# A change to a kernel

A Trainium2 kernel in Tile for eight cores. Each change is traced through the code before it is run; then its result is given, and at the end why.

## The inputs

From the reference program:

~~~python
D_MODEL = 1024
BATCH = 1
SEQ = 1024
DEPTH = 2
RMS_EPS = 1e-5
CONV_WIDTH = 4
MLSTM_HEADS = 4
MLSTM_DH = D_MODEL // (2 * MLSTM_HEADS)
MLSTM_W = MLSTM_HEADS * MLSTM_DH
MLSTM_CHUNK = 64
DIFF_HEADS = 4
DIFF_DH = D_MODEL // (4 * DIFF_HEADS)
DIFF_DV = 2 * DIFF_DH
DIFF_QK_W = DIFF_HEADS * DIFF_DH
DIFF_W = DIFF_HEADS * DIFF_DV
Q_BLOCK = 128
AB_SPLITS = (2 * MLSTM_W, MLSTM_W, MLSTM_W, MLSTM_HEADS, MLSTM_HEADS,
             2 * DIFF_QK_W, 2 * DIFF_QK_W, DIFF_W)
AB_IN = sum(AB_SPLITS)
AB_OUT_IN = MLSTM_W + DIFF_W
SSM_INNER = 2 * D_MODEL
SSM_HEADDIM = 64
SSM_HEADS = SSM_INNER // SSM_HEADDIM
SSM_STATE = 128
SSM_GROUPS = 8
SSM_HPG = SSM_HEADS // SSM_GROUPS
SSM_CONV_CH = SSM_INNER + 2 * SSM_GROUPS * SSM_STATE
SSM_IN = SSM_INNER + SSM_CONV_CH + SSM_HEADS
SSM_CHUNK = 64
D_FF = 4 * D_MODEL
kernel_name = "hybrid_mlstm_diffattn_mamba2"
~~~

The reference program's inputs, by name, type and shape, before any split over the cores:

~~~text
x: bfloat16 [1, 1024, 1024]
norm_mix_g: bfloat16 [2, 1024]
norm_mlp_g: bfloat16 [2, 1024]
ab_w_in: bfloat16 [1, 1024, 3592]
ab_conv_w: bfloat16 [1, 4, 1024]
ab_conv_b: bfloat16 [1, 1024]
ab_i_bias: bfloat16 [1, 4]
ab_f_bias: bfloat16 [1, 4]
ab_mnorm_g: bfloat16 [1, 512]
ab_lam_q1: bfloat16 [1, 64]
ab_lam_k1: bfloat16 [1, 64]
ab_lam_q2: bfloat16 [1, 64]
ab_lam_k2: bfloat16 [1, 64]
ab_dnorm_g: bfloat16 [1, 512]
ab_w_out: bfloat16 [1, 1024, 1024]
ssm_w_in: bfloat16 [1, 1024, 6176]
ssm_conv_w: bfloat16 [1, 4, 4096]
ssm_conv_b: bfloat16 [1, 4096]
ssm_dt_bias: bfloat16 [1, 32]
ssm_a_log: bfloat16 [1, 32]
ssm_d: bfloat16 [1, 32]
ssm_norm_g: bfloat16 [1, 2048]
ssm_w_out: bfloat16 [1, 2048, 1024]
mlp_w1: bfloat16 [2, 1024, 4096]
mlp_w2: bfloat16 [2, 4096, 1024]
final_g: bfloat16 [1024]
~~~

## The kernel

This version passes the check below. Parts that the changes do not touch are left out, as marked.

~~~python
import math
import ml_dtypes
import numpy as np
from concourse import bass, mybir
P = 128
BF = mybir.dt.bfloat16
F32 = mybir.dt.float32
A = mybir.ActivationFunctionType
O = mybir.AluOpType
AX = mybir.AxisListType
D = 1024
HT = 512
EPS = 1e-5
LAM_INIT = 0.8 - 0.6 * math.exp(-0.3 * 0)
# ... lines 15 to 17 left out
LN_SET = "natural_log_exp_and_others"
# ... lines 19 to 21 left out
def _tables():
    i = np.arange(P)
    ident = np.eye(P)
    upper = (i[:, None] <= i[None, :]).astype(np.float64)
# ... lines 26 to 28 left out
    square = np.concatenate([ident, upper, lower_strict, future, ones], axis=1)
    alibi = np.zeros((8, 2, D))
    pos = np.arange(D)
# ... lines 32 to 40 left out
class Net:
    def __init__(self, tc, ins, outs):
        self.tc, self.nc, self.ins, self.out = tc, tc.nc, ins, outs[0]
    def ps(self, dtype=F32, free=512):
        return self.psum.tile([P, free], dtype, name="ps", tag="ps", bufs=self.banks[0])
    def pj(self, dtype=F32, free=512):
        return self.psum.tile([P, free], dtype, name="pj", tag="pj", bufs=self.banks[1])
    def mm(self, out, lhsT, rhs, start, stop):
        return self.nc.tensor.matmul(out, lhsT, rhs, start=start, stop=stop)
    def pn(self):
        return self.psum.tile([P, 512], F32, name="pn", tag="pn", bufs=self.banks[2])
    def banked(self, name, ps, pj, pn=0):
        self.banks = (ps, pj, pn)
        return self.tc.tile_pool(name=name, bufs=1, space=bass.MemoryType.PSUM, reuse_waits="tile")
    def after(self, inst, prev, sync=False):
        if inst is None or prev is None:
# ... lines 57 to 59 left out
        self.tc.add_manual_dep(
            get(inst), get(prev).name, mybir.DependencyInfo(kind, mybir.DependencyReason.DATA),
            reason="issue order")
    def log1p_exp(self, out, x):
        nc = self.nc
        nc.scalar.preload_act_table_set(LN_SET)
        nc.scalar.activation(out, x, A.Exp)
        nc.scalar.activation(out, out, A.Ln, bias=self.one)
    def load_inputs(self):
        nc, ins, cst = self.nc, self.ins, self.cst
# ... lines 70 to 74 left out
        self.gx = self.mx.tile([8, P], BF, name="gx")
        nc.scalar.dma_start(out=self.gx[:], in_=ins["norm_mix_g"][0, :].rearrange("(r c) -> r c", c=P))
        nc.scalar.preload_act_table_set(LN_SET)
        early = self.mx.tile([20, P], BF, name="early")
        self.xa = []
        for i in range(4):
            t = self.wk.tile([P, D], BF, name=f"xa{i}", tag=f"pb{i % 2}", bufs=2)
            nc.sync.dma_start(out=t[:], in_=ins["x"][0, P * i:P * i + P, :])
            self.xa.append(t)
        self.xo = self.mx.tile([P, D], BF, name="xo")
        for half in range(2):
            nc.sync.dma_start(
                out=self.xo[64 * half:64 * half + 64, :],
                in_=ins["x"][0, bass.ds(pid * 64 + HT * half, 64), :],
            )
        self.ident, self.upper, self.lstrict, self.future, self.ones = (
            sq[:, P * j:P * (j + 1)] for j in range(5)
        )
        late = cst.tile([P, P], BF, name="late")
        nc.gpsimd.memset(late[:], 0.0)
        hs = bass.ds(h4 * P, P)
# ... lines 96 to 102 stand in the diff
        nc.sync.dma_start(out=wab[:, :, 384:512], in_=src[:, :, bass.ds(h4 * P + 1536, P)])
        for j in (2, 0, 1):
            nc.sync.dma_start(out=wab[:, :, P * j:P * j + P], in_=src[:, :, bass.ds(base + 512 * j, P)])
        self.wab = wab
        self.wgate = self.mx.tile([P, 8, 2], BF, name="wgate")
        s = nc.sync
        s.dma_start(out=early[R_MQ:R_MQ + 4, :], in_=ins["ab_conv_w"][0, :, hs])
        s.dma_start(out=early[R_MK:R_MK + 4, :], in_=ins["ab_conv_w"][0, :, bass.ds(h4 * P + 512, P)])
        bcast(s, 0, ins["ab_i_bias"][0:1, :], 4)
        bcast(s, 4, ins["ab_f_bias"][0:1, :], 4)
# ... lines 113 to 118 left out
        self.raw = [self.mx.tile([P, 3 + D], BF, name=f"raw{j}") for j in range(2)]
        self.qk = [self.mx.tile([P, D], BF, name=f"qk{j}") for j in range(2)]
        self.QA = [self.qk[0], self.raw[0]]
        self.KA = [self.qk[1], self.raw[1]]
        alibi = nc.inline_tensor(al_np.reshape(16, D), name="tab_alibi")
        for m in range(2):
            s.dma_start(out=self.KA[m][64:66, 0:D], in_=alibi[bass.ds(pid * 2, 2), :])
        lam4 = self.mx.tile([P, 4, 64], BF, name="lam4")
        for j, n in enumerate(("ab_lam_q1", "ab_lam_k1", "ab_lam_q2", "ab_lam_k2")):
            s.dma_start(out=lam4[:, j, :], in_=ins[n][0:1, :].broadcast_to([P, 64]))
# ... lines 129 to 132 left out
    def late_loads(self):
        nc, ins, late, pid, s = self.nc, self.ins, self.late, self.pid, self.nc.sync
# ... lines 135 to 138 left out
        def bcast(c0, src_ap, n):
            self.after(s.dma_start(out=self.small[:, c0:c0 + n], in_=src_ap.broadcast_to([P, n])), g)
# ... lines 141 to 168 left out
    def load_ring(self, src, n, first=0):
        out = []
        for k in range(first, first + n):
            t = self.wpool.tile([P, D], BF, name="wr", tag="wr")
# ... lines 173 to 175 left out
    def prep(self):
        nc, cst, wk = self.nc, self.cst, self.wk
# ... lines 178 to 187 left out
        pw = self.pj()
        for _ in range(6):
            self.mm(pw[:], self.ident, self.one_row[:], True, True)
        pg = self.ps(BF, D)
# ... lines 192 to 194 left out
        self.hs0 = self.mx.tile([P, 8, 64], BF, name="hs0")
        self.h0 = self.ev0
        xs = self.xa + [self.xo]
        st = cst.tile([P, 5, 2], F32, name="st0")
        xns = {}
        def stat(i):
            xn = wk.tile([P, D], BF, name="xn", tag="dT", bufs=2)
            nc.scalar.activation(xn[:], xs[i][:], A.Square, accum_out=st[:, i, 0:1])
            nc.scalar.activation(st[:, i, 1:2], st[:, i, 0:1], A.Ln, scale=1.0 / D, bias=self.eps)
            xns[i] = xn
        def scale(i):
            nc.scalar.activation(st[:, i, 1:2], st[:, i, 1:2], A.Exp, scale=-0.5)
            nc.vector.tensor_scalar(xns[i][:], xs[i][:], st[:, i, 1:2], None, op0=O.mult)
        def turn(i):
            pt = self.ps(BF, D)
            for k in range(8):
                nc.tensor.transpose(pt[:, P * k:P * k + P], xns[i][:, P * k:P * k + P], self.ident)
            p3 = pt[:].rearrange("p (k t) -> p k t", k=8)
            if i < 4:
                h0a = self.ev0[0][:].rearrange("p k r t -> p k (r t)")
                nc.vector.tensor_tensor(h0a[:, :, P * i:P * i + P], p3,
                                        gcol[:].unsqueeze(2).broadcast_to([P, 8, P]), op=O.mult)
            else:
                nc.vector.tensor_tensor(self.hs0[:], p3[:, :, 64:128],
                                        gcol[:].unsqueeze(2).broadcast_to([P, 8, 64]), op=O.mult)
        stat(0)
        scale(0)
        for i in range(1, 5):
            stat(i)
            scale(i)
# ... lines 225 to 230 stand in the diff
        nc.gpsimd.tensor_copy(self.f_ones[:], self.ones)
        self.f_ident = cst.tile([P, P], F32, name="f_ident")
        nc.gpsimd.tensor_copy(self.f_ident[:], self.ident)
        self.f_lstrict = cst.tile([P, P], F32, name="f_lstrict")
        nc.gpsimd.tensor_copy(self.f_lstrict[:], self.lstrict)
        self.ecols = cst.tile([P, 20], F32, name="ecols")
        self.xres = [cst.tile([P, 8, 64], BF, name=f"xr0_{h}") for h in range(2)]
        self.late_loads()
    def early_cols(self):
        nc = self.nc
        pr = self.pj(BF, D)
        nc.tensor.transpose(pr[:, 0:20], self.early[:], self.ident[0:20, 0:20])
        nc.vector.tensor_copy(self.ecols[:], pr[:, 0:20])
        self.scale_w1(0, range(8), nc.gpsimd)
    def own_rows(self):
        nc = self.nc
        px = self.pj(BF, D)
        for k in range(8):
            nc.tensor.transpose(px[:, P * k:P * k + P], self.xo[:, P * k:P * k + P], self.ident)
        p3 = px[:].rearrange("p (k t) -> p k t", k=8)
        for h in range(2):
            nc.scalar.copy(self.xres[h][:], p3[:, :, 64 * h:64 * h + 64])
    def late_prep(self):
        nc = self.nc
        pr = self.ps(BF, D)
        nc.tensor.transpose(pr[:, 0:P], self.late[:], self.ident)
        self.lcols = self.cst.tile([P, P], F32, name="lcols")
        nc.vector.tensor_copy(self.lcols[:], pr[:, 0:P])
    def col(self, r):
        return self.ecols[:, r:r + 1] if r < L0 else self.lcols[:, r - L0:r - L0 + 1]
    def scale_w1(self, l, ks, eng):
        for k in ks:
            eng.tensor_scalar(
                self.w1[l][:, k, :], self.w1[l][:, k, :],
                self.col((R_GM0, R_GM1)[l] + k), None, op0=O.mult)
# ... lines 266 to 279 left out
    def project(self, ev, wt, c0):
        ps = self.pj()
        for k in range(8):
            self.mm(ps[:], wt[:, k, c0:c0 + P], self.rhs(ev, k), k == 0, k == 7)
        return ps
    def mlstm_setup(self):
        nc, pool = self.nc, self.mx
        h4 = self.pid % 4
        nc.vector.tensor_copy(self.wgate[:, :, 0:1], self.wab[:, :, bass.ds(h4 + 512, 1)])
        nc.vector.tensor_copy(self.wgate[:, :, 1:2], self.wab[:, :, bass.ds(h4 + 516, 1)])
        nc.vector.tensor_copy(self.wab[:, :, 512:514], self.wgate[:])
        nc.vector.memset(self.raw[0][:, 0:3], 0.0)
        nc.vector.memset(self.raw[1][:, 0:3], 0.0)
        nc.vector.memset(self.vext[:, :, 128:129], 1.0)
        nc.vector.memset(self.pre[:, 0:1], 0.0)
    def mlstm_setup2(self):
        nc, pool = self.nc, self.mx
# ... lines 297 to 303 left out
    def m_values(self, hf, st, b):
        nc, wk = self.nc, self.wk
        ev = self.h0[hf]
        nb = 4 * hf
        if b == 0:
            st["og", hf] = wk.tile([P, 4, P], F32, name="og", tag="th", bufs=2)
        pv = self.pj()
        for k in range(8):
            self.mm(pv[:, 0:258], ev[:, k, 2 * b:2 * b + 2, :].rearrange("p r t -> p (r t)"),
                    self.wab[:, k, 256:514], k == 0, k == 7)
        nc.vector.tensor_copy(st["G"][:, :, nb + b:nb + b + 1], pv[:, 256:258].unsqueeze(2))
        nc.vector.tensor_copy(self.vext[:, nb + b, 0:128], pv[:, 0:128])
        nc.scalar.copy(st["og", hf][:, b, :], pv[:, 128:256])
    def s8(self, st, name):
        st[name] = self.wk.tile([P, 8], F32, name=name, tag=f"{name}8")
        return st[name]
    def m_gate1(self, st):
        nc = self.nc
        G = st["G"]
        f1 = self.s8(st, "f1")
        nc.vector.tensor_scalar(f1[:], G[:, 1, :], self.gb[:, 1:2], None, op0=O.add)
        na = self.s8(st, "na")
        nc.vector.scalar_tensor_tensor(na[:], f1[:], -1.0, f1[:], op0=O.mult, op1=O.min)
        nc.scalar.activation(na[:], na[:], A.Exp)
        nc.scalar.activation(na[:], na[:], A.Ln, bias=self.one)
        lf = self.s8(st, "lf")
        nc.vector.scalar_tensor_tensor(lf[:], f1[:], 0.0, na[:], op0=O.min, op1=O.subtract)
        nc.vector.tensor_tensor_scan(self.pre[:, 1:9], lf[:], self.zero.broadcast_to([P, 8]),
                                     self.pre[:, 0:1], op0=O.add, op1=O.add)
    def m_gate2(self, st):
        nc, wk = self.nc, self.wk
        pF = self.ps()
        self.mm(pF[:, 0:8], self.f_upper[:], st["lf"][:], True, False)
        self.mm(pF[:, 0:8], self.f_ones[:], self.pre[:, 0:8], False, True)
        F = self.s8(st, "F")
        nc.vector.tensor_copy(F[:], pF[:, 0:8])
        nc.vector.scalar_tensor_tensor(self.u[:], st["G"][:, 0, :], self.gb[:, 0:1], F[:], op0=O.add, op1=O.subtract)
        for hf in range(2):
            st["du", hf] = du = wk.tile([P, 4, P], F32, name="du", tag="du", bufs=2)
            for b in range(4):
                c = 4 * hf + b
                nc.vector.tensor_scalar(du[:, b, :], self.f_ident[:], self.u[:, c:c + 1], None, op0=O.mult)
        nc.vector.tensor_scalar(self.ub[:], self.u[:], LN_SCALE, None, op0=O.add)
    def m_gate3(self, hf, st):
        nc = self.nc
        pU = self.ps()
        self.mm(pU[:], self.f_ones[:], st["du", hf][:].rearrange("p b t -> p (b t)"), True, True)
        init = 0.0 if hf == 0 else self.Mb[0][:, 511:512]
        nc.vector.tensor_tensor_scan(self.Mb[hf][:], pU[:], self.zero.broadcast_to([P, HT]), init,
                                     op0=O.max, op1=O.max)
    def m_diag(self, hf, st):
        nc, wk = self.nc, self.wk
        u = self.u[:, 4 * hf:4 * hf + 4]
        dd = wk.tile([P, 4, P], F32, name="dd", tag="du", bufs=2)
        Mb3 = self.Mb[hf][:].rearrange("p (b t) -> p b t", b=4)
        nc.vector.tensor_tensor(dd[:], Mb3, u.unsqueeze(2).broadcast_to([P, 4, P]), op=O.subtract)
        nc.vector.tensor_scalar(dd[:], dd[:], 0.0, None, op0=O.max)
        st["ed", hf] = ed = wk.tile([P, 4, P], BF, name="ed", tag=f"ed{hf}")
# ... lines 362 to 377 stand in the diff
        nc = self.nc
# ... lines 379 to 385 stand in the diff
        self.nc.scalar.copy(self.raw[qi][:, 3 + t0:3 + t0 + HT], ps[:])
    def m_conv(self, hf, qi):
        nc = self.nc
        t0 = HT * hf
        pc = self.pj()
        for j in range(4):
            self.mm(pc[:], self.mdiag[:, 4 * qi + j, :], self.raw[qi][:, t0 + j:t0 + j + HT], j == 0, False)
        self.mm(pc[:], self.mdiag[:, 8 + qi, :], self.one_row[:], False, True)
# ... lines 394 to 419 stand in the diff
        ss = wk.tile([P, 4], F32, name="ss", tag=f"ss{hf}")
        junk = wk.tile([P, P], BF, name="jk", tag="jk")
        st["m", hf] = m = wk.tile([P, 4], F32, name="m", tag=f"m{hf}")
        den = wk.tile([P, 4], F32, name="den", tag=f"den{hf}")
        for b in range(4):
            dst = pN[b // 2][:, 129 * (b % 2):129 * (b % 2) + 129]
            for j in range(nb + b + 1):
                self.mm(dst, st["PT", hf][j][:, P * b:P * b + P], self.vext[:, j, :], j == 0, j == nb + b)
            if b % 2:
                i = b // 2
                for c in (b - 1, b):
                    nc.scalar.activation(junk[:], pN[i][:, 129 * (c % 2):129 * (c % 2) + 128], A.Square,
# ... lines 432 to 437 stand in the diff
        nc.vector.tensor_tensor(m[:], m[:], ss[:], op=O.add)
    def m_out(self, hf, st):
        nc = self.nc
        m = st["m", hf]
        nc.scalar.activation(m[:], m[:], A.Ln, scale=1.0 / P)
        nc.scalar.activation(m[:], m[:], A.Exp, scale=-0.5)
        hm = self.wk.tile([P, 4, P], BF, name="hm", tag="hm")
        pT = self.ps(BF, D)
        for b in range(4):
            src = st["pN", hf][b // 2][:, 129 * (b % 2):129 * (b % 2) + 128]
            nc.vector.scalar_tensor_tensor(hm[:, b, :], src, m[:, b:b + 1], st["go", hf][:, b, :],
                                           op0=O.mult, op1=O.mult)
        for b in range(4):
            nc.tensor.transpose(pT[:, P * b:P * b + P], hm[:, b, :], self.ident)
        nc.scalar.activation(self.mo[hf][:], pT[:, 0:HT], A.Copy, scale=self.col(R_MG))
    def mlstm_arm(self):
        st = {}
        self.nc.scalar.preload_act_table_set(LN_SET)
        st["G"] = self.wk.tile([P, 2, 8], F32, name="G", tag="G8")
# ... lines 457 to 462 left out
            self.m_values(1, st, b)
        self.m_gate1(st)
        self.m_proj(0, 0)
        self.nc.scalar.preload_act_table_set(EXP_SET)
        self.m_gate2(st)
        self.m_proj(0, 1)
        self.m_sig(0, st)
        self.m_sig(1, st)
        self.m_conv(0, 0)
        self.m_gate3(0, st)
# ... lines 473 to 504 stand in the diff
        nc.vector.tensor_tensor(pr[:, 0, :], self.lam4[:, 0, :], self.lam4[:, 1, :], op=O.mult)
        nc.vector.tensor_tensor(pr[:, 1, :], self.lam4[:, 2, :], self.lam4[:, 3, :], op=O.mult)
        s2 = pool.tile([P, 2], F32, name="lams2")
        nc.vector.tensor_reduce(s2[:], pr[:], axis=AX.X, op=O.add)
        nc.scalar.activation(s2[:], s2[:], A.Exp)
        self.nlam = pool.tile([P, 1], F32, name="nlam")
        nc.vector.tensor_tensor(self.nlam[:], s2[:, 1:2], s2[:, 0:1], op=O.subtract)
        nc.vector.tensor_scalar(self.nlam[:], self.nlam[:], -LAM_INIT, None, op0=O.add)
    def d_proj(self, hf, qi):
        nc = self.nc
        t0 = HT * hf
        dst = (self.QA, self.KA)[qi]
        ps = self.project(self.h0[hf], self.wab, P * qi)
        nc.scalar.copy(dst[0][0:64, t0:t0 + HT], ps[0:64, :])
        nc.vector.tensor_copy(dst[1][0:64, t0:t0 + HT], ps[64:128, :])
    def d_values(self, hf):
        ev = self.h0[hf]
        nb = 4 * hf
        for i in range(2):
            pv = self.pj()
            for b in range(2):
                t = 2 * i + b
                for k in range(8):
                    self.mm(pv[:, P * b:P * b + P], ev[:, k, 2 * t:2 * t + 2, :].rearrange("p r t -> p (r t)"),
                            self.wab[:, k, 256:384], k == 0, k == 7)
# ... lines 530 to 536 stand in the diff
        for c in range(0, nk, HT):
            n = min(HT, nk - c)
            last = c + n == nk
            self.mm(ps[:, c:c + n], self.QA[m][0:66, P * blk:P * blk + P], self.KA[m][0:66, c:c + n], True, not last)
            if last:
                self.mm(ps[:, nk - P:nk], self.ident, self.future, False, True)
# ... lines 543 to 553 stand in the diff
        st["l", blk, m] = l
    def d_coef(self, st, blk):
        nc, wk = self.nc, self.wk
        cc = wk.tile([P, 2], F32, name="cc", tag="cc", bufs=2)
        nc.vector.tensor_tensor(cc[:, 0:1], st["l", blk, 0], self.nlam[:], op=O.mult)
        nc.vector.reciprocal(cc[:, 1:2], st["l", blk, 1])
        st["dg", blk] = dg = wk.tile([P, P], BF, name="dg", tag="dg", bufs=2)
        nc.vector.tensor_scalar(dg[:], self.ident, cc[:, 0:1], cc[:, 1:2], op0=O.mult, op1=O.mult)
    def d_turn(self, st, blk):
        nc, wk = self.nc, self.wk
        nk = (blk + 1) * P
        dT = wk.tile([P, D], BF, name="dT", tag="dT", bufs=2)
        P0, P1, dg = st["P", blk, 0], st["P", blk, 1], st["dg", blk]
        for gi, c in enumerate(range(0, nk, HT)):
            n = min(HT, nk - c)
            pd = self.pj()
            for i in range(n // P):
                sl = slice(c + P * i, c + P * i + P)
                self.mm(pd[:, P * i:P * i + P], P0[:, sl], self.ident, True, False)
                self.mm(pd[:, P * i:P * i + P], P1[:, sl], dg[:], False, True)
            if gi == 0:
                nc.scalar.copy(dT[:, c:c + n], pd[:, 0:n])
            else:
                nc.vector.tensor_copy(dT[:, c:c + n], pd[:, 0:n])
        st["dT", blk] = dT
# ... lines 579 to 594 stand in the diff
        nc.scalar.activation(q[:], q[:], A.Ln, scale=1.0 / P)
# ... lines 596 to 602 stand in the diff
        pT = self.pj(BF, D)
        for b in range(4):
            nc.tensor.transpose(pT[:, P * b:P * b + P], st["hm"][:, b, :], self.ident)
# ... lines 606 to 612 stand in the diff
        V = lambda b: self.d_pv(st, b)
# ... lines 614 to 650 stand in the diff
        self.d_out2(st, 1)
        self.d_out1(st, 0)
        self.d_out2(st, 0)
    def send_mo(self, hf):
        self.send_a2a(self.mo[hf][:].rearrange("p (s f) -> p s f", s=8), self.mrecv[hf][:])
    def mixer0(self):
        tc = self.tc
        nc = self.nc
        mx = self.mx
        self.vext = mx.tile([P, 8, 129], BF, name="vext")
        self.pre = mx.tile([P, 9], F32, name="pre")
        self.u = mx.tile([P, 8], F32, name="u")
        self.ub = mx.tile([P, 8], F32, name="ub")
        self.Mb = [mx.tile([P, HT], F32, name=f"Mb{j}") for j in range(2)]
        with tc.If(self.pid < 4) as c:
# ... lines 666 to 672 stand in the diff
    def out_proj0(self, hf):
        mr = self.mrecv[hf]
        return self.out_proj(hf, self.w_out0, lambda k: mr[:, k, :], 8, self.xres[hf], 0)
    def out_proj(self, hf, w, rhs_k, nk, xin, l):
        nc, act = self.nc, self.act
        ps = self.ps()
        n = 8 * nk
        for d in range(8):
            for k in range(nk):
                self.mm(ps[:, 64 * d:64 * d + 64], w[k][:, P * d:P * d + P], rhs_k(k), k == 0, k == nk - 1)
        p3 = ps[:].rearrange("p (d t) -> p d t", d=8)
        xb = act.tile([P, 8, 64], BF, name=f"xb{l}_{hf}", tag=f"xb{hf}")
        nc.vector.tensor_tensor(xb[:], p3, xin[:], op=O.add)
        self.send_ag(xb, self.ev1[l][hf])
        x1 = act.tile([P, 8, 64], F32, name=f"x1{l}_{hf}", tag=f"x1{hf}")
        nc.vector.tensor_tensor(x1[:], p3, xin[:], op=O.add)
        return x1
    def square(self, x):
        sq = self.act.tile([P, 8, 64], BF, name="sqx", tag="sqx", bufs=2)
        self.nc.scalar.activation(sq[:], x[:], A.Square)
        return sq
    def sumsq(self, sq):
        ps = self.ps()
        for d in range(8):
            self.mm(ps[:, 0:64], self.ones, sq[:, d, :], d == 0, d == 7)
        return ps
    def mlp_s1(self, l, hf):
# ... lines 700 to 702 left out
        for f in range(4):
            ps = self.pj()
            for k in range(8):
                self.mm(ps[:], self.w1[l][:, k, P * f:P * f + P], self.rhs(ev, k), k == 0, k == 7)
            r = act.tile([P, HT], BF, name="rl", tag="rl", bufs=2)
            nc.scalar.activation(r[:], ps[:], A.Relu)
# ... lines 709 to 713 left out
    def mlp_rr(self, sq):
# ... lines 715 to 717 left out
        nc.vector.tensor_scalar(rr[:], pss[:, 0:64], 1.0 / D, EPS, op0=O.mult, op1=O.add)
        nc.vector.reciprocal(rr[:], rr[:])
        return rr
    def mlp_s2(self, l, hf, x1, rr, out):
        nc, act = self.nc, self.act
        ps = self.ps()
        hr = self.hrecv[l][hf]
        for s in range(8):
            for f in range(4):
                for d in range(8):
                    k = 4 * s + f
                    self.mm(ps[:, 64 * d:64 * d + 64], self.w2[l][k][:, P * d:P * d + P],
                            hr[:, s, 64 * f:64 * f + 64], k == 0 and d == 0, k == 31 and d == 7)
# ... lines 731 to 734 left out
        nc.vector.tensor_tensor(x2[:], p3, rr[:].unsqueeze(1).broadcast_to([P, 8, 64]), op=O.mult)
        nc.vector.tensor_tensor(x2[:], x2[:], x1[:], op=O.add)
        out.append(x2)
    def rstd(self, sq):
# ... lines 739 to 741 left out
        nc.scalar.activation(rs[:], pss[:, 0:64], A.Ln, scale=1.0 / D, bias=self.eps)
        nc.scalar.activation(rs[:], rs[:], A.Exp, scale=-0.5)
        return rs
    def send_norm(self, x, sq, hf):
# ... lines 746 to 748 left out
        nc.vector.tensor_tensor(hb[:], x[:], rs[:].unsqueeze(1).broadcast_to([P, 8, 64]), op=O.mult)
        return self.send_ag(hb, self.ev2[hf])
    def ssm_load(self):
        nc, ins, cst, pid = self.nc, self.ins, self.cst, self.pid
# ... lines 753 to 760 left out
    def ssm_setup(self):
        nc, sp = self.nc, self.sp
        for k in range(8):
            nc.vector.tensor_scalar(self.wss[:, k, :], self.wss[:, k, :], self.col(R_GX1 + k), None, op0=O.mult)
        self.sdiag = sp.tile([P, 20, P], BF, name="sdiag")
        for j in range(20):
            nc.vector.tensor_scalar(self.sdiag[:, j, :], self.ident, self.col(R_ST + j), None, op0=O.mult)
        sm = self.small
        self.Aneg = sp.tile([P, 4], F32, name="Aneg")
        nc.scalar.activation(self.Aneg[:], sm[:, 12:16], A.Exp)
        nc.vector.tensor_scalar(self.Aneg[:], self.Aneg[:], -1.0, None, op0=O.mult)
        dc = sp.tile([P, 2], F32, name="dcol")
        for i in range(2):
            nc.vector.tensor_copy(dc[0:64, i:i + 1], sm[0:64, 16 + 2 * i:17 + 2 * i])
            nc.vector.tensor_copy(dc[64:128, i:i + 1], sm[64:128, 17 + 2 * i:18 + 2 * i])
        self.ddiag = sp.tile([P, 2, P], BF, name="ddiag")
        for i in range(2):
            nc.vector.tensor_scalar(self.ddiag[:, i, :], self.ident, dc[:, i:i + 1], 0.5, op0=O.mult, op1=O.mult)
        self.sraw = [sp.tile([P, 3 + HT], BF, name=f"sraw{j}") for j in range(4)]
        for t in self.sraw:
            nc.vector.memset(t[:, 0:3], 0.0)
        self.S = [sp.tile([P, 4, 64], F32, name=f"S{i}") for i in range(2)]
        nc.vector.memset(self.S[0][:], 0.0)
        self.Sb = None
    def ssm_proj(self, hf, st):
# ... lines 786 to 792 left out
        st["ss"] = sk.tile([P, 4], F32, name="sss", tag="sss", bufs=2)
        for c in range(4):
            pz = self.pj()
            for k in range(8):
                self.mm(pz[:, 0:260], ev[:, k, 2 * c:2 * c + 2, :].rearrange("p r t -> p (r t)"),
                        self.wss[:, k, 0:260], k == 0, k == 7)
            nc.scalar.copy(zr[:, c, :], pz[:, 0:256])
            nc.vector.tensor_tensor(dt[:, c, :], pz[:, 256:260], self.small[:, 8:12], op=O.add)
# ... lines 801 to 804 left out
        nc.scalar.activation(na[:], na[:], A.Exp)
        nc.scalar.activation(na[:], na[:], A.Ln, bias=self.one)
        nc.scalar.preload_act_table_set(EXP_SET)
# ... lines 808 to 812 left out
        st.update(dth=dth, dh=dh, dl=dl, ex=ex, dA=dA)
        yield
        def proj(j):
# ... lines 816 to 818 left out
            nc.scalar.copy(self.sraw[j][:, 3:3 + HT], ps[:])
        def silu(dst, src, pre=None):
# ... lines 821 to 825 left out
            nc.scalar.activation(th[:], src, A.Tanh, scale=0.5)
            nc.vector.scalar_tensor_tensor(dst, th[:], 1.0, src, op0=O.add, op1=O.mult)
        def conv(j):
            pc = self.pj()
            for i in range(4):
                self.mm(pc[:], self.sdiag[:, 4 * j + i, :], self.sraw[j][:, i:i + HT], i == 0, False)
            self.mm(pc[:], self.sdiag[:, 16 + j, :], self.one_row[:], False, True)
            silu(xc[j][:], pc[:])
        proj(2)
        nc.vector.scalar_tensor_tensor(dt[:], dt[:], 0.0, na[:], op0=O.max, op1=O.add)
        nc.vector.tensor_tensor(dA[:], dt[:], self.Aneg[:].unsqueeze(1).broadcast_to([P, 4, 4]), op=O.mult)
# ... lines 837 to 844 left out
        self.mm(pe[:, 0:16], self.f_upper[:], dAf, True, True)
        self.mm(pe[:, 16:32], self.f_lstrict[:], dAf, True, True)
        self.mm(pe[:, 32:48], self.f_ones[:], dAf, True, True)
        nc.scalar.activation(ex[:].rearrange("p a c h -> p (a c h)"), pe[:, 0:48], A.Exp)
# ... lines 849 to 865 left out
    def ssm_mask(self, c, st):
        R = self.sk.tile([P, 2, 4, P], BF, name="R", tag="R", bufs=2)
        ub = self.upper.unsqueeze(1).broadcast_to([P, 4, P])
        for i, d in enumerate((st["dh"], st["dl"])):
            self.nc.gpsimd.tensor_tensor(R[:, i], ub, d[:, c, :].unsqueeze(2).broadcast_to([P, 4, P]), op=O.mult)
        st["R", c] = R
    def ssm_seg(self, c, st):
        R = st["R", c]
        pseg = self.ps()
        for i in range(2):
            self.mm(pseg[:], self.lstrict, R[:, i].rearrange("p h t -> p (h t)"), i == 0, i == 1)
        st["dec", c] = dec = self.sk.tile([P, 4, P], BF, name="dec", tag="dec", bufs=4)
        self.nc.scalar.activation(dec[:].rearrange("p h t -> p (h t)"), pseg[:], A.Exp)
    def ssm_chunks(self, hf, st):
        nc, sk = self.nc, self.sk
        xc, zs, ex, dth, so, ss = (st[n] for n in ("xc", "zs", "ex", "dth", "so", "ss"))
        cs = [slice(P * c, P * c + P) for c in range(4)]
        upper4 = self.upper.unsqueeze(1).broadcast_to([P, 4, P])
        px = self.ps(BF, D)
# ... lines 885 to 888 left out
        nc.vector.tensor_tensor(xdt[:], px[:].rearrange("p (h e) -> p h e", h=16),
                                dth[:].rearrange("p c h -> p (c h)").unsqueeze(2).broadcast_to([P, 16, 64]), op=O.mult)
        xs = sk.tile([P, 16, 64], BF, name="xs", tag="xs")
        nc.vector.tensor_tensor(xs[:], xdt[:],
                                ex[:, 1].rearrange("p c h -> p (c h)").unsqueeze(2).broadcast_to([P, 16, 64]), op=O.mult)
        yield
        pcb = self.ps()
        for c in range(4):
            self.mm(pcb[:, cs[c]], xc[2][:, cs[c]], xc[3][:, cs[c]], True, True)
        pxb = self.ps(BF, D)
# ... lines 899 to 901 left out
        nc.scalar.activation(BT[:], pxb[:, 0:HT], A.Copy, scale=0.25)
# ... lines 903 to 908 left out
        for c in range(4):
            if c % 2 == 0:
                pl[c // 2] = self.ps()
            if not (hf == 1 and c == 3):
                self.mm(pl[c // 2][:, 256 * (c % 2):256 * (c % 2) + 256], BT[:, cs[c]],
                        xs[:, 4 * c:4 * c + 4, :].rearrange("p h e -> p (h e)"), True, True)
        PT = []
        for c in range(4):
            t = sk.tile([P, 4, P], BF, name="sPT", tag="sPT", bufs=4)
            nc.vector.tensor_tensor(t[:], cbm[:, c, :].unsqueeze(1).broadcast_to([P, 4, P]), st["dec", c][:], op=O.mult)
            PT.append(t)
        yield
        for c in range(4):
            Sb.append(self.Sb)
            if not (hf == 1 and c == 3):
                src = pl[c // 2][:, 256 * (c % 2):256 * (c % 2) + 256].rearrange("p (h e) -> p h e", h=4)
                old, new = self.S
                for h in range(4):
                    nc.vector.scalar_tensor_tensor(new[:, h, :], old[:, h, :], ex[:, 2, c, h:h + 1], src[:, h, :],
                                                   op0=O.mult, op1=O.add)
                self.S = [new, old]
                self.Sb = sk.tile([P, 4, 64], BF, name="Sb", tag="Sb", bufs=5)
                nc.scalar.copy(self.Sb[:], new[:])
# ... lines 932 to 936 left out
        for q in range(2):
            py = self.ps()
            po = self.ps()
            for c in (2 * q, 2 * q + 1):
                o = 256 * (c % 2)
                for i in range(2):
                    self.mm(py[:, o + P * i:o + P * i + P], xc[i][:, cs[c]], self.ddiag[:, i, :],
                            c % 2 == 0 and i == 0, False)
                for h in range(4):
                    self.mm(py[:, o + 64 * h:o + 64 * h + 64], PT[c][:, h, :], xdt[:, 4 * c + h, :], False,
# ... lines 947 to 949 left out
            first = Sb[2 * q] is None
            for c in (2 * q, 2 * q + 1):
                o = 256 * (c % 2)
                if Sb[c] is not None:
                    self.mm(po[:, o:o + 256], xc[3][:, cs[c]], Sb[c][:].rearrange("p h e -> p (h e)"), True, True)
# ... lines 955 to 957 left out
            nc.vector.tensor_tensor(y[:, h0:8, :], po[:].rearrange("p (h e) -> p h e", h=8)[:, h0:8, :],
                                    e.unsqueeze(2).broadcast_to([P, 8 - h0, 64]), op=O.mult)
            y2 = y[:].rearrange("p h e -> p (h e)")
            c0 = 64 * h0
            nc.vector.tensor_tensor(y2[:, c0:], y2[:, c0:], py[:, c0:], op=O.add)
# ... lines 963 to 967 left out
            for c in (2 * q, 2 * q + 1):
                nc.scalar.activation(jk[:], yz[:, c, :], A.Square, accum_out=ss[:, c:c + 1])
            yield
        q = sk.tile([P, 4], F32, name="sq_", tag="sq_", bufs=2)
        nc.vector.tensor_scalar(q[:], ss[:], 1.0 / 256, 4.0 * EPS, op0=O.mult, op1=O.add)
# ... lines 973 to 977 left out
        pT = self.ps(BF, D)
# ... lines 979 to 981 left out
        for i in range(2):
            src = pT[:, HT * i:HT * i + HT].rearrange("p (s t) -> p s t", s=8)
            nc.scalar.activation(so[:, :, i, :], src, A.Copy, scale=self.col(R_SG + i))
        self.send_a2a(so[:].rearrange("p s i t -> p s (i t)"), self.srecv[hf][:])
    def gained(self, x):
        self.nc.vector.tensor_tensor(
            x[:], x[:], self.lcols[:, R_GF - L0:R_GF - L0 + 8].unsqueeze(2).broadcast_to([P, 8, 64]), op=O.mult)
    def final1(self, hf, x, sq):
        rs = self.rstd(sq)
        yb = self.act.tile([P, 8, 64], BF, name="yfb", tag=f"xb{hf}")
        self.nc.vector.tensor_tensor(yb[:], x[:], rs[:].unsqueeze(1).broadcast_to([P, 8, 64]), op=O.mult)
        return yb
    def final2(self, hf, yb):
        nc, act = self.nc, self.act
        pt = self.ps(BF, D)
        for d in range(8):
            pp = 64 * (d // 4)
            nc.tensor.transpose(pt[pp:pp + 64, P * (d % 4):P * (d % 4) + P], yb[:, d, :], self.ident)
        fs = act.tile([P, HT], BF, name="fs", tag="rl", bufs=2)
        nc.vector.tensor_copy(fs[:], pt[:, 0:HT])
# ... lines 1002 to 1008 left out
    def run(self):
# ... lines 1010 to 1014 left out
        ):
# ... lines 1016 to 1018 left out
            self.evB = [cst.tile([P, 8, 8, 64], BF, name=f"evB{j}") for j in range(2)]
            self.ev0, self.ev2 = self.evA, self.evA
            self.ev1 = [self.evB, self.evB]
# ... lines 1022 to 1026 left out
            shared = self.evA + self.evB + self.mrecv + hrecv + self.srecv
            with tc.collective(replica_groups=GROUPS, shared_outs=[t[:] for t in shared], sems=18) as self.cc:
                with tc.tile_pool(name="act", bufs=1) as self.act:
                    with tc.tile_pool(name="mx", bufs=1) as self.mx, tc.tile_pool(name="wk", bufs=1) as self.wk:
                        with tc.manual_schedule(engines=ENGINES):
                            with self.banked("pp", 5, 3) as self.psum:
# ... lines 1033 to 1035 left out
                    with (
                        tc.tile_pool(name="sp", bufs=1, reuse_waits="tile") as self.sp,
                        tc.tile_pool(name="sk", bufs=1, reuse_waits="tile") as self.sk,
                        self.banked("pb", 4, 4) as self.psum,
                    ):
                        with tc.manual_schedule(engines=ENGINES):
                            self.back()
    def back(self):
        nc = self.nc
        x1 = [self.out_proj0(0), self.out_proj0(1)]
        sq1 = [self.square(x) for x in x1]
        self.ssm_load()
        self.w2[0] += self.load_ring(self.ins["mlp_w2"][0], 8, 24)
        rr = []
        for hf in range(2):
# ... lines 1051 to 1060 stand in the diff
        sq2 = [self.square(x2[0])]
# ... lines 1062 to 1070 stand in the diff
        self.zs2 = self.act.tile([P, 2, 4, 256], BF, name="zs2", tag="hid1")
        self.flip = 0
        sts = [{}, {}]
        def seg(hf, c):
            self.ssm_seg(c, sts[hf])
            if c < 2:
                self.ssm_mask(c + 2, sts[hf])
        for i, _ in enumerate(self.ssm_proj(0, sts[0])):
            if i == 2:
                self.send_norm(x2[1], sq2[1], 1)
            if 6 <= i <= 9:
                seg(0, i - 6)
        nc.scalar.preload_act_table_set(LN_SET)
        pb = self.ssm_proj(1, sts[1])
        ca = self.ssm_chunks(0, sts[0])
        for i, _ in enumerate(pb):
            next(ca, None)
# ... lines 1088 to 1094 left out
        next(cb)
        next(cb)
# ... lines 1097 to 1101 left out
        for _ in range(5):
            next(cb)
        sq3 = [self.square(x3[0])]
        next(cb, None)
        next(cb, None)
        s1 = self.mlp_s1(1, 0)
        next(s1)
        next(s1)
# ... lines 1110 to 1119 left out
        nc.scalar.preload_act_table_set(LN_SET)
# ... lines 1121 to 1135 left out
~~~

## The check

Each version is built for the chip and then run in the instruction-level simulator with its race detector on. The run must end, and the outputs must be finite and agree with the reference within bounds. A version can fail by a data race, a semaphore race, a deadlock, NaN or inf, wrong values, a read of memory that it has not written, or a refusal by the build. The simulator fills memory that was never written with NaN and refuses most reads of bytes that still belong to an earlier tile. Tile gives a tile its slot at its first write; tiles of one tag take their slots in the order in which the code first writes them, while other ready work may be reordered; a deadlock over slots is found when the kernel is built.

## Change 1, to the kernel above

~~~diff
--- before.py
+++ after.py
@@ -96,7 +96,7 @@
         self.small = small = cst.tile([P, 24], BF, name="small")
         def bcast(eng, c0, src_ap, n):
             eng.dma_start(out=small[:, c0:c0 + n], in_=src_ap.broadcast_to([P, n]))
-        wab = self.mx.tile([P, 8, 520], BF, name="wab")
+        wab = self.mx.tile([P, 8, 520], BF, name="wab", tag="wab")
         src = ins["ab_w_in"][0].rearrange("(k p) c -> p k c", p=P)
         base = pid * P + (pid // 4) * 1544
         nc.sync.dma_start(out=wab[:, :, 512:520], in_=src[:, :, 2048:2056])
@@ -225,6 +225,8 @@
             turn(i - 1)
         turn(4)
         self.send_ag(self.hs0, self.ev0[1])
+        for m in range(2):
+            nc.gpsimd.memset(self.QA[m][64:66, 0:D], 1.0)
         self.f_upper = cst.tile([P, P], F32, name="f_upper")
         nc.gpsimd.tensor_copy(self.f_upper[:], self.upper)
         self.f_ones = cst.tile([P, P], F32, name="f_ones")
@@ -362,16 +364,20 @@
         nc.scalar.activation(ed[:], dd[:], A.Exp, scale=-1.0, bias=self.lnsc)
     def m_mask(self, hf, st):
         ed = st["ed", hf]
-        self.nc.vector.tensor_tensor(ed[:], ed[:], self.upper.unsqueeze(1).broadcast_to([P, 4, P]), op=O.mult)
+        self.nc.gpsimd.tensor_tensor(ed[:], ed[:], self.upper.unsqueeze(1).broadcast_to([P, 4, P]), op=O.mult)
+    def m_last(self, hf, st):
+        nc = self.nc
+        if "md" not in st:
+            self.s8(st, "md")
+        md = st["md"]
+        for b in range(4):
+            junk = self.wk.tile([P, P], BF, name="jkf", tag="jkf", bufs=2)
+            nc.vector.scalar_tensor_tensor(junk[:], self.Mb[hf][:, P * b:P * b + P], 1.0, self.f_ident[:],
+                                           op0=O.mult, op1=O.mult, accum_out=md[:, 4 * hf + b:4 * hf + b + 1])
     def m_gate4(self, st):
         nc = self.nc
-        junk = self.wk.tile([P, P], F32, name="jkf", tag="jkf")
-        md = self.s8(st, "md")
-        for b in range(8):
-            nc.vector.scalar_tensor_tensor(junk[:], self.Mb[b // 4][:, P * (b % 4):P * (b % 4) + P], 1.0,
-                                           self.f_ident[:], op0=O.mult, op1=O.mult, accum_out=md[:, b:b + 1])
         ng = self.s8(st, "ng")
-        nc.vector.tensor_tensor(ng[:], st["F"][:], md[:], op=O.add)
+        nc.vector.tensor_tensor(ng[:], st["F"][:], st["md"][:], op=O.add)
         nc.vector.tensor_scalar(ng[:], ng[:], -1.0, 40.0, op0=O.mult, op1=O.min)
         nc.scalar.activation(ng[:], ng[:], A.Exp)
     def m_sig(self, hf, st):
@@ -379,7 +385,7 @@
         og = st["og", hf]
         st["go", hf] = go = self.wk.tile([P, 4, P], BF, name="go", tag=f"go{hf}")
         nc.scalar.activation(og[:], og[:], A.Tanh, scale=0.5)
-        nc.vector.tensor_scalar(go[:], og[:], 0.5, 0.5, op0=O.mult, op1=O.add)
+        nc.gpsimd.tensor_scalar(go[:], og[:], 0.5, 0.5, op0=O.mult, op1=O.add)
     def m_proj(self, hf, qi):
         t0 = HT * hf
         ps = self.project(self.h0[hf], self.wab, P * qi)
@@ -394,26 +400,39 @@
         th = self.wk.tile([P, HT], F32, name="th", tag="th", bufs=2)
         nc.scalar.activation(th[:], pc[:], A.Tanh, scale=0.5)
         nc.vector.scalar_tensor_tensor(self.qk[qi][:, t0:t0 + HT], th[:], 1.0, pc[:], op0=O.add, op1=O.mult)
+    def m_exp(self, hf, st, js):
+        nc, wk = self.nc, self.wk
+        for j in js:
+            e0 = max(j - 4 * hf + 1, 0) * P
+            if e0 == HT:
+                continue
+            if hf == 0:
+                if j % 2 == 0:
+                    st["Et"] = wk.tile([P, 2, HT], BF, name="E", tag="dT", bufs=2)
+                E = st["Et"][:, j % 2, :]
+            else:
+                if j == 0:
+                    st["EB"] = self.mx.tile([P, 8, 520], BF, name="EB", tag="wab")
+                E = st["EB"][:, j, 0:HT]
+            nc.scalar.activation(E[:, e0:HT], self.Mb[hf][:, e0:HT], A.Exp, scale=-1.0, bias=self.ub[:, j:j + 1])
+            st["E", hf, j] = E
     def m_score(self, hf, st, j):
         nc, wk = self.nc, self.wk
         t0 = HT * hf
         jb = j - 4 * hf
         c0 = max(jb, 0) * P
         e0 = max(jb + 1, 0) * P
-        E = wk.tile([P, HT], BF, name="E", tag="dT", bufs=2)
-        if e0 < HT:
-            nc.scalar.activation(E[:, e0:HT], self.Mb[hf][:, e0:HT], A.Exp, scale=-1.0, bias=self.ub[:, j:j + 1])
         pS = self.ps()
         self.mm(pS[:, c0:HT], self.qk[1][:, P * j:P * j + P], self.qk[0][:, t0 + c0:t0 + HT], True, True)
         if j % 2 == 0:
             st["ptp"] = wk.tile([P, 2, HT], BF, name="ptp", tag=f"pb{j // 2 % 2}", bufs=2)
         pt = st["ptp"][:, j % 2, :]
+        if e0 < HT:
+            nc.vector.tensor_tensor(pt[:, e0:HT], pS[:, e0:HT], st["E", hf, j][:, e0:HT], op=O.mult)
         if jb >= 0:
             nc.vector.tensor_tensor(pt[:, c0:e0], pS[:, c0:e0], st["ed", hf][:, jb, :], op=O.mult)
-        if e0 < HT:
-            nc.vector.tensor_tensor(pt[:, e0:HT], pS[:, e0:HT], E[:, e0:HT], op=O.mult)
         st.setdefault(("PT", hf), []).append(pt)
-    def m_pv(self, hf, st):
+    def m_pv(self, hf, st, last):
         nc, wk = self.nc, self.wk
         nb = 4 * hf
         st["pN", hf] = pN = [self.pn(), self.pn()]
@@ -432,6 +451,10 @@
                                          accum_out=ss[:, c:c + 1])
                 src = pN[i][:, 0:258].rearrange("p (b c) -> p b c", c=129)[:, :, 128]
                 nc.vector.tensor_copy(den[:, 2 * i:2 * i + 2], src)
+        if last is not None:
+            last(0, st)
+            last(1, st)
+            self.m_gate4(st)
         nc.vector.scalar_tensor_tensor(m[:], den[:], -1.0, den[:], op0=O.mult, op1=O.max)
         nc.vector.tensor_tensor(m[:], m[:], st["ng"][:, nb:nb + 4], op=O.max)
         nc.vector.scalar_tensor_tensor(m[:], m[:], EPS * P, m[:], op0=O.mult, op1=O.mult)
@@ -473,32 +496,30 @@
         self.m_proj(1, 0)
         self.m_conv(0, 1)
         self.m_diag(0, st)
+        self.m_exp(0, st, range(4))
         self.m_gate3(1, st)
         self.m_proj(1, 1)
+        self.m_mask(0, st)
         self.m_conv(1, 0)
-        self.m_mask(0, st)
-        self.own_rows()
+        self.m_diag(1, st)
         self.m_conv(1, 1)
-        self.nc.scalar.preload_act_table_set(LN_SET)
+        self.m_mask(1, st)
         for j in range(4):
             self.m_score(0, st, j)
-        self.m_diag(1, st)
-        for j in range(2):
-            self.m_score(1, st, j)
-        self.m_mask(1, st)
-        self.m_gate4(st)
-        self.m_pv(0, st)
-        for j in range(2, 5):
-            self.m_score(1, st, j)
+        self.m_exp(1, st, range(8))
+        self.nc.scalar.preload_act_table_set(LN_SET)
+        self.m_score(1, st, 0)
+        self.m_score(1, st, 1)
+        self.m_pv(0, st, self.m_last)
+        self.m_score(1, st, 2)
+        self.m_score(1, st, 3)
+        self.own_rows()
+        self.m_score(1, st, 4)
         self.m_out(0, st)
         for j in range(5, 8):
             self.m_score(1, st, j)
-        self.m_pv(1, st)
+        self.m_pv(1, st, None)
         self.m_out(1, st)
-    def diff_setup(self):
-        nc = self.nc
-        for m in range(2):
-            nc.vector.memset(self.QA[m][64:66, 0:D], 1.0)
     def diff_lam(self):
         nc, pool = self.nc, self.mx
         pr = pool.tile([P, 2, 64], F32, name="lampr")
@@ -530,7 +551,7 @@
             self.nc.scalar.copy(self.vext[:, nb + 2 * i:nb + 2 * i + 2, 0:128],
                                 pv[:, 0:256].rearrange("p (b e) -> p b e", b=2))
             yield
-    def d_score(self, st, blk, m):
+    def d_mm(self, st, blk, m):
         nc, wk = self.nc, self.wk
         nk = (blk + 1) * P
         ps = self.psum.tile([P, D], F32, name="sc", tag="sc", bufs=2)
@@ -543,11 +564,17 @@
         nm = wk.tile([P, 1], F32, name="nm", tag="nm", bufs=4)
         nc.vector.tensor_reduce(nm[:], ps[:, 0:nk], axis=AX.X, op=O.max)
         nc.vector.tensor_scalar(nm[:], nm[:], -0.125, None, op0=O.mult)
+        st["sc", blk, m] = ps, nm
+    def d_exp(self, st, blk, m):
+        nc, wk = self.nc, self.wk
+        nk = (blk + 1) * P
+        ps, nm = st["sc", blk, m]
         pb = wk.tile([P, D], BF, name=f"pb{m}", tag=f"pb{m}", bufs=2)
         hf, b = blk // 4, blk % 4
         if ("l0a", hf) not in st:
             st["l0a", hf] = wk.tile([P, 4], F32, name="l0a", tag=f"l0a{hf}")
             st["ss", hf] = wk.tile([P, 4], F32, name="dss", tag=f"dss{hf}")
+            st["hr", hf] = wk.tile([P, 4, P], F32, name="hr", tag="du", bufs=2)
         l = st["l0a", hf][:, b:b + 1] if m == 0 else wk.tile([P, 1], F32, name="l", tag="l", bufs=4)[:]
         nc.scalar.activation(pb[:, 0:nk], ps[:, 0:nk], A.Exp, scale=0.125, bias=nm[:], accum_out=l)
         st["P", blk, m] = pb
@@ -579,16 +606,15 @@
     def d_pv(self, st, blk):
         nc = self.nc
         hf, b = blk // 4, blk % 4
-        if ("pN", hf) not in st:
-            st["pN", hf] = self.pn()
-        pN = st["pN", hf]
+        pN = self.pj()
         for j in range(blk + 1):
-            self.mm(pN[:, P * b:P * b + P], st["dT", blk][:, P * j:P * j + P], self.vext[:, j, 0:128], j == 0, j == blk)
+            self.mm(pN[:, 0:P], st["dT", blk][:, P * j:P * j + P], self.vext[:, j, 0:128], j == 0, j == blk)
         junk = self.wk.tile([P, P], BF, name="jk", tag="jk")
-        nc.scalar.activation(junk[:], pN[:, P * b:P * b + P], A.Square, accum_out=st["ss", hf][:, b:b + 1])
+        nc.scalar.activation(junk[:], pN[:, 0:P], A.Square, accum_out=st["ss", hf][:, b:b + 1])
+        nc.scalar.copy(st["hr", hf][:, b, :], pN[:, 0:P])
     def d_out1(self, st, hf):
         nc, wk = self.nc, self.wk
-        l0a, ss, pN = st["l0a", hf], st["ss", hf], st["pN", hf]
+        l0a, ss, hr = st["l0a", hf], st["ss", hf], st["hr", hf]
         q = wk.tile([P, 4], F32, name="dq", tag=f"dq{hf}")
         nc.vector.scalar_tensor_tensor(q[:], l0a[:], EPS * P, l0a[:], op0=O.mult, op1=O.mult)
         nc.vector.tensor_tensor(q[:], q[:], ss[:], op=O.add)
@@ -596,7 +622,7 @@
         nc.scalar.activation(q[:], q[:], A.Exp, scale=-0.5)
         st["hm"] = hm = wk.tile([P, 4, P], BF, name="hm", tag="hm")
         for b in range(4):
-            nc.vector.tensor_scalar(hm[:, b, :], pN[:, P * b:P * b + P], q[:, b:b + 1], 1.0 - LAM_INIT,
+            nc.vector.tensor_scalar(hm[:, b, :], hr[:, b, :], q[:, b:b + 1], 1.0 - LAM_INIT,
                                     op0=O.mult, op1=O.mult)
     def d_out2(self, st, hf):
         nc = self.nc
@@ -606,7 +632,6 @@
         nc.scalar.activation(self.mo[hf][:], pT[:, 0:HT], A.Copy, scale=self.col(R_DG))
     def diff_arm(self):
         st = {}
-        self.diff_setup()
         va, vb = self.d_values(0), self.d_values(1)
         C = lambda b: self.d_coef(st, b)
         T = lambda b: self.d_turn(st, b)
@@ -614,37 +639,34 @@
         order = [3, 2, 7, 6, 5, 4, 1, 0]
         def step(i, fill=None):
             blk = order[i]
-            self.d_score(st, blk, 0)
+            self.d_mm(st, blk, 0)
+            self.d_exp(st, blk, 0)
             if i > 0:
                 C(order[i - 1])
-            self.d_score(st, blk, 1)
-            if i > 1:
-                V(order[i - 2])
+            self.d_mm(st, blk, 1)
             if fill is not None:
                 fill()
             if i > 0:
                 T(order[i - 1])
+            self.d_exp(st, blk, 1)
+            if i > 1:
+                V(order[i - 2])
         self.d_proj(0, 0)
         self.d_proj(0, 1)
         self.early_cols()
         self.diff_lam()
-        self.d_score(st, 3, 0)
         next(va)
-        next(va)
-        self.d_score(st, 3, 1)
+        step(0, lambda: next(va))
         self.d_proj(1, 0)
         step(1, lambda: self.d_proj(1, 1))
         step(2, lambda: next(vb))
-        next(vb)
-        step(3)
-        self.own_rows()
+        step(3, lambda: next(vb))
         step(4)
-        step(5)
+        step(5, self.own_rows)
         step(6)
-        V(5)
         step(7)
+        C(0)
         self.d_out1(st, 1)
-        C(0)
         V(1)
         T(0)
         V(0)
@@ -666,7 +688,7 @@
             with self.banked("pm", 3, 3, 2) as self.psum:
                 self.mlstm_arm()
         with c.Else():
-            with self.banked("pd", 0, 2, 2) as self.psum:
+            with self.banked("pd", 0, 4, 0) as self.psum:
                 self.diff_arm()
         self.send_mo(0)
         self.send_mo(1)
@@ -1051,10 +1073,13 @@
             for i, _ in enumerate(self.mlp_s1(0, hf)):
                 if i == 1:
                     rr.append(self.mlp_rr(sq1[hf]))
-        self.late_prep()
+                if hf == 1 and i == 1:
+                    self.late_prep()
         self.load_w1(1)
         w_so = self.load_ring(self.ins["ssm_w_out"][0], 16)
         x2 = []
+        self.ssm_setup()
+        self.scale_w1(1, range(8), nc.vector)
         for _ in self.mlp_s2(0, 0, x1[0], rr[0], x2):
             pass
         nc.scalar.preload_act_table_set(LN_SET)
@@ -1062,9 +1087,6 @@
         for i, _ in enumerate(self.mlp_s2(0, 1, x1[1], rr[1], x2)):
             if i == 2:
                 self.send_norm(x2[0], sq2[0], 0)
-                self.ssm_setup()
-            if i == 5:
-                self.scale_w1(1, range(8), nc.vector)
         sq2.append(self.square(x2[1]))
         self.w2[1] = self.load_ring(self.ins["mlp_w2"][1], 32)
         self.zr2 = self.act.tile([P, 2, 4, 256], BF, name="zr2", tag="hid0")
~~~

### Trace

1. The hunks in order.
 - `wab` gets the explicit tag "wab" in pool `mx` (bufs=1).
 - `prep` gains GpSimd memsets of `QA[m][64:66, 0:D]`.
 - `m_mask` moves to GpSimd. `m_last` is split out of `m_gate4`, with tag "jkf" now BF and bufs=2.
 - `m_sig` computes `go` on GpSimd.
 - `m_exp` is new: E for half 0 in tag "dT", and `EB` `[P, 8, 520]` BF in tag "wab" for half 1. `m_score` reads `st["E", hf, j]`.
 - `m_pv` takes `last`. `mlstm_arm` is reordered and `diff_setup` goes.
 - `d_score` splits into `d_mm` and `d_exp`, and `hr` appears in tag "du".
 - `d_pv` uses `pj`, and `d_out1` reads `hr`.
 - `diff_arm` is reordered. PSUM pool "pd" goes from 0,2,2 to 0,4,0.
 - `late_prep`, `ssm_setup` and `scale_w1(1)` move in `back`.

2. QA memset. `QA = [qk[0], raw[0]]`, so cores in the mLSTM arm also get ones in `raw[0][64:66, 0:3]`. Could the conv padding stay 1? `mlstm_setup` clears `self.raw[0][:, 0:3]`. It also writes `self.vext`, which is created in `mixer0`, so it is traced after `mixer0` creates that tile. The call in `prep` comes earlier on the printed path, since `prep` fills `ev0`, which the mixer reads as `self.h0`. The later clear wins under tracked write-after-write order. Columns 3 onward are rewritten by `m_proj`, and `qk[0]` by `m_conv`. On the diff cores, `d_proj` writes rows 0:64 only, so rows 64:66 hold ones before the score matmul reads `[0:66]`.

3. GpSimd operands. `ed`, `upper`, `og` and `go` are all SBUF tiles, and the Trainium skill's PSUM page bars GpSimd only from PSUM. `go` is read in `m_out` and `ed` in `m_score`; both are semaphore-tracked tiles.

4. `m_last`. `md` is made once through `s8`, F32 `[P, 8]`. Half 0 fills columns 0..3 and half 1 fills 4..7. `m_gate4` runs inside `m_pv(0, ...)` after both and before `st["ng"]` is read. `m_pv(1, st, None)` finds `ng` made. The junk is BF, but the accumulator output is F32. `Mb[1]` is written by `m_gate3(1)`, earlier.

5. Half 0 of `m_exp`. j=0: e0=128, a new "dT" tile, row 0. j=1: e0=256, row 1. j=2: e0=384, second tile. j=3: e0=512, skipped, and `m_score` skips the read by `e0 < HT`. Tile size is 2·512·2 = 2048 bytes, the same as `xn` `[P, D]` BF. Two tiles fit two slots once the `xn` tiles are done.

6. Half 1 indices. j=0..3 give e0=0, j=4 gives 128, j=6 gives 384, and j=7 is skipped. Each write `[e0:512]` equals its read. Row length 520 holds 512. The size equals that of `wab`, 8·520·2 = 8320 bytes, so there is no growth.

7. The slot of `EB`. Pool `mx` is opened with bufs=1 and both tiles have tag "wab", so one slot serves both. The first write to `EB` is in `self.m_exp(1, st, range(8))`, inside `with tc.If(self.pid < 4)`. It needs `wab` released, and a release depends on all accessors of the tile. Accessors in the mLSTM arm are `m_values`, `mlstm_setup` and `m_proj`; the last, `self.m_proj(1, 1)`, stands before `m_exp(1)`. Within this arm the order of the accesses is clean. Are there accessors elsewhere?

8. There are: `d_proj` calls `self.project(self.h0[hf], self.wab, P * qi)`, and `d_values` reads `self.wab[:, k, 256:384]`. Both stand in `c.Else()`, traced after the `If` body. The `If` block and its `Else` are scheduled as one discrete unit. So the release of `wab`, which is loaded before the `If` and read in both arms, likely comes only after the whole unit, while the `Exp` writing `EB` inside the unit waits on that release. At run time a core takes only one arm, but the printed lines show no second tile or per-arm release. Of the other shared tags, "dT", "pb0" and "pb1" have their pre-branch tiles `xn` and `xa` read only in `prep`, so they do not form this loop, and "du" has no pre-branch tile. This looks like a slot cycle; whether the builder treats the two arms as exclusive, no printed line shows.

9. Other mLSTM rotations. "du": du0, du1, dd0 after `m_gate3(0)`, dd1 after `m_gate3(1)`; fine. "pb0": half 0 j=0, half 1 j=0, then half 1 j=4, which needs the first freed by `m_pv(0)`; that call precedes `m_score(1, st, 4)`. `pn` keeps two banks: half 1 takes them after `m_out(0)`.

10. Diff arm banks. `sc` is `[P, D]` F32, 4096 bytes, two banks, times two = 4, plus four `pj` = 8. No call to `ps` or `pn` remains in the printed arm: `early_cols`, `own_rows`, `d_turn`, `d_pv` and `d_out2` all use `pj`.

11. Diff order. Step 0 is block 3; step 2 (block 7) runs V(3) after both `va` values. Step 4 runs V(7) after the two `vb` calls in steps 2 and 3. Step 6 runs V(5), step 7 runs V(4), then `d_out1(st, 1)`, so V of 7, 6, 5 and 4 is complete. V(1), T(0) and V(0) follow, with C(0) before T(0). "dT": T(i-1) in step i reuses the slot read by V(i-3) in step i-1. "pb0": `d_exp` of step i+1 reuses the slot read by T(i-1) in step i. `hr` takes two "du" slots, one per half, each column written in `d_pv` before `d_out1`. The Square and the copy both read `pN` on ScalarE.

12. `back`. `late_prep` writes `lcols` during the second `mlp_s1`, before `ssm_setup` and `scale_w1(1)`. `load_w1(1)` and `ssm_load` precede their readers. The bodies of these loads are partly left out, but their printed order before the readers is kept.

13. Weighing. Data flow, shapes, engines and the diff arm's slots close. The riskiest access is `EB` taking the slot of `wab` while the `Else` arm still reads `wab` in trace order. It would be met at the build on every schedule, as a wait for a release that cannot come before the waiting block. The reservation is whether the builder lets the arms release separately. The forecast is a deadlock over that slot.

Verdict before the run: it deadlocks (chance of passing: 40 in 100).

### Result

The version deadlocked.

~~~text
concourse.bass_interp.DeadlockException: Deadlock detected!
Tile EB_674 (needed by I-675, InstActivation from kernel.py::417) is waiting for a slot of tag 'wab' of pool 'mx' (bufs=1); all of that tag's slots are held by wab_156.
Tile ps_741 (needed by I-742, InstMatmult from kernel.py::49) is waiting for a slot of tag 'ps' (without tag= or offset=, a tile's tag is its name) of pool 'pm' (bufs=3); all of that tag's slots are held by ps_683, ps_687, ps_737.
If the tiles on a line above must be live at the same time, raise bufs= for their tag or give some of them another tag.
Core 0, ins I-676, InstActivation from kernel.py::417 deadlocked waiting for instruction I-675, InstActivation from kernel.py::417 to start in instruction I-676
Core 0, ins I-677, InstActivation from kernel.py::417 deadlocked waiting for instruction I-676, InstActivation from kernel.py::417 to start in instruction I-677
Core 0, ins I-682, InstLoadActFuncSet from kernel.py::510 deadlocked waiting for instruction I-681, InstActivation from kernel.py::417 to start in instruction I-682
Core 0, ins I-686, InstTensorTensor from kernel.py::431 deadlocked waiting for instruction I-675, InstActivation from kernel.py::417 to complete in instruction I-686
Core 0, ins I-689, InstTensorTensor from kernel.py::431 deadlocked waiting for instruction I-676, InstActivation from kernel.py::417 to complete in instruction I-689
Core 0, ins I-689, InstTensorTensor from kernel.py::431 deadlocked waiting for instruct
~~~

## Trying a fix

Steps 7 and 8 found it: EB_674, needed by I-675, wants the single "wab" slot of pool mx, held by wab_156 until the whole `If`/`Else` is over. Half 1 needs room inside the arm without any slot release.

~~~diff
--- before.py
+++ after.py
@@ -412,7 +412,5 @@
                 E = st["Et"][:, j % 2, :]
             else:
-                if j == 0:
-                    st["EB"] = self.mx.tile([P, 8, 520], BF, name="EB", tag="wab")
-                E = st["EB"][:, j, 0:HT]
+                E = self.wab[:, j, 0:HT]
             nc.scalar.activation(E[:, e0:HT], self.Mb[hf][:, e0:HT], A.Exp, scale=-1.0, bias=self.ub[:, j:j + 1])
             st["E", hf, j] = E
~~~

Half 1 now writes its exponentials into `wab` itself, so no second tile waits for a release. Dtype and shape already match, and no space is added. The writes wait for the matmuls of `self.m_proj(1, 1)`, the arm's last reader. `mlstm_setup` already writes `wab` inside the If while the Else reads it, so the cross-arm pattern is not new. The remaining risk is a second fault in the moved PSUM or `back` work, including left-out lines; printed rotations close, so a pass is likely. Chance of passing: 85 in 100.

The patched version passed the check.

The run confirms that without the second tile the build's deadlock is gone, and no second fault showed; the patched version was not run on a chip. The patch cures the fault and keeps the early exponentials, giving up only the separate tile. `tag="wab"` on `wab` is now idle. A tag of its own for `EB` would need 8320 bytes more per partition. The forecast guesses that `mlstm_setup` runs inside the If: its call stands in left-out lines.

## Why change 1 failed

A slot is released only after every accessor of its tile in the code, whichever arm a core takes, and an `If` block is scheduled as one unit together with its `Else`; here `wab` is loaded before that unit and read in both arms, so its slot comes free only behind the unit. Both rules come from how Tile orders the code. Before the change, each E in the arm drew on "dT", whose earlier tiles `xn` had their printed reads in `prep`, before the branch, and `wab` shared its slot with no other tile.

On a chip. The build stops while the instructions are being ordered, so no program exists and nothing reaches a chip.

The trace in hindsight. The forecast was right. Steps 7 and 8 decided it: the readers of `wab` in the mLSTM arm that are printed all stand before the write, yet `EB`, first written inside the `If`, still waits for the slot held by `wab_156`, which is loaded before the branch and has readers in the `Else` arm too. The run settles the reservation in steps 8 and 13 about arms releasing separately. Step 2 is loose in its reason: the calls of `prep` and `mlstm_setup` are not printed, and their order is an inference. Step 12 leaned on left-out load bodies. The pass of the patched version bears out that the other rotations and the moves in `back` hide no further fault that the check finds.

To carry over. When a tile first written inside a Tile `If` arm reuses the tag of an older tile, list every access to the older tile, reads and writes, including those before the branch, in the `Else` arm and after the branch, because the slot is released only after all of them, and the `If` with its `Else` is scheduled as one unit: an older tile also accessed outside the arm may keep its slot until that unit is over.
